# A change to a kernel

A Trainium2 kernel in Tile. Each change is traced through the code before it is run; then its result is given, and at the end why.

## The inputs

From the reference program:

~~~python
D_MODEL = 2048
BATCH = 1
SEQ = 256
DEPTH = 2
HEAD_DIM = 64
MIX_WIDTH = D_MODEL
RW_WIDTH = MIX_WIDTH // 2
AT_WIDTH = MIX_WIDTH - RW_WIDTH
RW_HEADS = RW_WIDTH // HEAD_DIM
AT_HEADS = AT_WIDTH // HEAD_DIM
GQA_GROUP = 4
AT_KV_HEADS = AT_HEADS // GQA_GROUP
KV_WIDTH = AT_KV_HEADS * HEAD_DIM
DECAY_RANK = max(32, int(round(1.8 * D_MODEL ** 0.5 / 32)) * 32)
ICLR_RANK = DECAY_RANK
WINDOW = 128
BLOCK = 128
ROPE_THETA = 10000.0
NORM_EPS = 1e-6
LNX_EPS = 64e-5
RW_SHIFT_WIDTH = 3 * RW_WIDTH + DECAY_RANK + ICLR_RANK
IN_COLS = RW_SHIFT_WIDTH + RW_WIDTH + AT_WIDTH + 2 * KV_WIDTH + AT_WIDTH
kernel_name = "hybrid_rwkv7_swa_sink_encoder"
_drawn_inputs = setup_inputs
def setup_inputs(seed: int = 0) -> dict:
    key = jax.random.key(seed)
    ks = jax.random.split(key, 18)
    f32 = jnp.float32
    nrm = lambda k, shape, s: jax.random.normal(k, shape, f32) * s
    x = nrm(ks[0], (BATCH, SEQ, D_MODEL), 1.0)
    positions = (jnp.arange(SEQ, dtype=jnp.int32)[None, :]
                 + jax.random.randint(ks[1], (BATCH, 1), 0, 1024, dtype=jnp.int32))
    norm_g = 1.0 + nrm(ks[2], (DEPTH, D_MODEL), 0.02)
    w_in = nrm(ks[3], (DEPTH, D_MODEL, IN_COLS), D_MODEL ** -0.5)
    shift_mu = jax.random.uniform(ks[4], (DEPTH, 2, RW_SHIFT_WIDTH), f32, 0.0, 0.5)
    profile = jnp.tile(-6.5 + 5.0 * jnp.linspace(0.0, 1.0, HEAD_DIM, dtype=f32) ** 0.85, RW_HEADS)
    w0 = profile + nrm(ks[5], (DEPTH, 2, RW_WIDTH), 0.1)
    decay_up = nrm(ks[6], (DEPTH, 2, DECAY_RANK, RW_WIDTH), 0.5 * DECAY_RANK ** -0.5)
    a0 = nrm(ks[7], (DEPTH, 2, RW_WIDTH), 0.1)
    iclr_up = nrm(ks[8], (DEPTH, 2, ICLR_RANK, RW_WIDTH), 0.5 * ICLR_RANK ** -0.5)
    k_k = 0.85 + nrm(ks[9], (DEPTH, RW_WIDTH), 0.02)
    k_a = 1.0 + nrm(ks[10], (DEPTH, RW_WIDTH), 0.02)
    r_k = nrm(ks[11], (DEPTH, RW_HEADS, HEAD_DIM), 0.1)
    lnx_g = 1.0 + nrm(ks[12], (DEPTH, RW_WIDTH), 0.02)
    lnx_b = nrm(ks[13], (DEPTH, RW_WIDTH), 0.02)
    sink = nrm(ks[14], (DEPTH, AT_HEADS), 0.5)
    w_out = nrm(ks[15], (DEPTH, MIX_WIDTH, D_MODEL), MIX_WIDTH ** -0.5)
    final_g = 1.0 + nrm(ks[16], (D_MODEL,), 0.02)
    return {"x": x, "positions": positions, "norm_g": norm_g, "w_in": w_in, "shift_mu": shift_mu,
            "w0": w0, "decay_up": decay_up, "a0": a0, "iclr_up": iclr_up, "k_k": k_k, "k_a": k_a,
            "r_k": r_k, "lnx_g": lnx_g, "lnx_b": lnx_b, "sink": sink, "w_out": w_out,
            "final_g": final_g}
def setup_inputs(seed=0):
    import zlib
    import numpy as np
    out = dict(_drawn_inputs(seed))
    spreads = {}
    factors = {'decay_up': 4.253,
     'k_k': 5.065,
     'k_a': 4.067,
     'lnx_g': 4.904,
     'lnx_b': 4.629,
     'sink': 8.0,
     'final_g': 2.905}
    for name, (base, spread) in spreads.items():
        noise = np.random.default_rng([zlib.crc32(name.encode()), seed]).standard_normal(out[name].shape)
        drawn = base * np.exp(spread * noise) if base else spread * noise
        out[name] = jnp.asarray(drawn.astype(out[name].dtype))
    for name, factor in factors.items():
        out[name] = (out[name] * factor).astype(out[name].dtype)
    return out
~~~

## The kernel

This version passes the check below. Parts that the changes do not touch are left out, as marked.

~~~python
from contextlib import ExitStack
import numpy as np
import concourse.bass as bass
import concourse.tile as tile
from concourse import mybir
from concourse._compat import with_exitstack
F32 = mybir.dt.float32
F32R = mybir.dt.float32r
F16 = mybir.dt.float16
BF16 = mybir.dt.bfloat16
U8 = mybir.dt.uint8
I32 = mybir.dt.int32
AF = mybir.ActivationFunctionType
ALU = mybir.AluOpType
AX = mybir.AxisListType
PSUM = bass.MemoryType.PSUM
D = 2048
T = 256
DEPTH = 2
RW = 1024
NKT = D // 128
NP = 8
RANK = 96
NORM_EPS = 1e-6
LNX_EPS = 64e-5
CHUNK = 64
NC = T // CHUNK
DECAY_C = -0.5 * float(np.exp(-0.5))
NEG = -1e30
P_NG, P_MU0, P_MU1, P_KK, P_KA, P_RK, P_LG, P_LB, P_A0 = 0, 16, 42, 68, 76, 84, 92, 100, 108
P_N = 124
NSH = 26
QG0 = 2 + 4 * 8 + 2
GROUPS = 32
STAGE_B = [0, 4, 6, 8, 10, 12, 14, 16, 18, 20, 21, 24, 30, 31]
STAGE_I = [0, 1, 4, 6, 8, 10, 12, 14, 16, 18, 20, 21, 24, 26, 28, 28]
STAGE_P = [9, 9, 10, 23, 26, 26, 27, 31]
ATT = [
    [3, 4, 10, 12, 15, 16, 20, 24, 28, 31],
    [0, 2, 3, 6, 8, 10, 12, 16, 18, 19, 20, 24, 24, 28],
    [0, 1, 13, 13, 16, 16, 17, 20, 21, 23, 24, 27, 31, 31, 31],
]
PRIO_B = 95
PREFETCH = 2
def _layout():
    names = ["ident", "ones", "bones", "cen", "gmf", "gmb"]
    off = {n: 128 * i for i, n in enumerate(names)}
    n = 128 * len(names)
    off["inv"] = n
    off["sgn"] = n + 1
# ... lines 51 to 55 left out
    off["eye"] = n
    return off, n + 64
MAGIC = 12582912.0
PI_IN = 3.1415925
def split_const(v, bits, n):
    parts = []
    rest = float(v)
    for i in range(n):
        q = 2.0 ** (int(np.floor(np.log2(abs(rest)))) - bits + 1)
        p = np.round(rest / q) * q if i < n - 1 else float(np.float32(rest))
        parts.append(float(p))
        rest -= p
    return parts
LEVELS = [1, 2, 4, 8, 16, 32]
C_OFF, C_N = _layout()
C_KEEP = C_OFF["band"]
def make_consts():
    c = np.zeros((128, C_N), np.float32)
    r = np.arange(128)
    blk = (r[:, None] // 64 == r[None, :] // 64).astype(np.float32)
    put = lambda n, v: c.__setitem__((slice(None), slice(C_OFF[n], C_OFF[n] + v.shape[1])), v)
    put("ident", np.eye(128, dtype=np.float32))
    put("ones", np.ones((128, 128), np.float32))
    put("bones", blk)
    put("cen", np.eye(128, dtype=np.float32) - blk / 64.0)
    jj, tt = (r % 64)[:, None], np.arange(64)[None, :]
    put("gmf", np.concatenate([jj < tt, jj <= tt], 1).astype(np.float32))
    put("gmb", np.concatenate([jj > tt, jj >= tt], 1).astype(np.float32))
    band = np.zeros((128, 2, 256), np.float32)
    i, k = r[:, None], r[None, :]
    band[:, 0, 128:] = np.where(k <= i, 0.0, NEG)
    band[:, 1, :128] = np.where(k >= i, 0.0, NEG)
# ... lines 88 to 95 left out
    for li, b in enumerate(LEVELS):
        lo = cols[(cols // b) % 2 == 0]
        up = cols[(cols // b) % 2 == 1]
        m[:, li, 0] = row[:, None] // b == lo[None, :] // b + 1
        m[:, li, 1] = row[:, None] // b == up[None, :] // b - 1
    put("lvl", m.reshape(128, -1))
    put("eye", (row[:, None] == cols[None, :]).astype(np.float32))
    return c
@with_exitstack
def hybrid_trunk_kernel(ctx, tc, xT, wi, wv, wo, par, fing, dup, iup, sink, pos, cst, out):
    nc = tc.nc
    V, A, G, PE, SY = nc.vector, nc.scalar, nc.gpsimd, nc.tensor, nc.sync
    def pool(name, bufs, **kw):
        return ctx.enter_context(tc.tile_pool(name=name, bufs=bufs, **kw))
    ctx.enter_context(tc.manual_schedule(engines={mybir.EngineType.PE}))
    cp = pool("cp", 1)
    wrp = pool("wrp", 3)
    wsp = pool("wsp", 2)
    sp = pool("sp", 1)
    big = pool("big", 4)
    dram = pool("dram", 1, space=bass.MemoryType.DRAM)
    ps_main = pool("ps_main", 2, space=PSUM)
    ps_c = pool("ps_c", 1, space=PSUM)
    ps_w = pool("ps_w", 4, space=PSUM)
    def wbank(name):
        return ps_w.tile([128, 512], F32, tag="w", name=name)
    def st(tag, shape, dt=F32, bufs=1):
        return sp.tile([128, *shape], dt, tag=tag, name=tag, bufs=bufs)
    def pick(t, rows, off, *dims):
        a = t[rows]
        return bass.AP(tensor=a.tensor, offset=a.offset + off, ap=[a.ap[0], *dims])
    every = slice(0, 128)
    half = (slice(0, 64), slice(64, 128))
    NL = len(LEVELS)
    PR = cp.tile([128, DEPTH, P_N], F32, name="PR")
    C = cp.tile([128, C_KEEP], F32, name="C")
    cc = lambda n, w=128: C[:, C_OFF[n] : C_OFF[n] + w]
    ident, ones, bones, cen = (cc(n) for n in ("ident", "ones", "bones", "cen"))
    gm = (cc("gmf"), cc("gmb"))
    def bigt(dt, name):
        return big.tile([128, NKT, T], dt, tag="big", name=name)
    def x_split(XH, XL, x, k, l):
        g = G0[:, k : k + 1] if l == 0 else PR[:, l, P_NG + k : P_NG + k + 1]
        A.activation(XH[:, k, :], x, AF.Copy, scale=g)
        V.scalar_tensor_tensor(XL[:, k, :], x, g, XH[:, k, :].bitcast(F32), op0=ALU.mult, op1=ALU.subtract)
    class Norm:
        def add(self, sums):
            pr = wbank("pr")
            self.rt = rt = st("rt", [2])
            self.dg = st("dg", [2, 128])
            for b in range(2):
                for i, a in enumerate(sums):
                    PE.matmul(pr[:, b : b + 1], a[:, b * 128 : (b + 1) * 128], ones[:, 0:1], start=(i == 0), stop=(i == len(sums) - 1))
            with tc.high_priority(offset=100):
                V.tensor_scalar(rt, pr[:, 0:2], 1.0 / D, NORM_EPS, op0=ALU.mult, op1=ALU.add)
                G.tensor_tensor(rt, rt, mhalf[:, 0:2], op=ALU.pow)
                for b in range(2):
                    V.tensor_scalar(self.dg[:, b, :], ident, rt[:, b : b + 1], None, op0=ALU.mult)
        def spread(self):
            pb = self.pb = wbank("pb")
            for b in range(2):
                PE.matmul(pb[:, b * 128 : (b + 1) * 128], ones, self.dg[:, b, :], start=True, stop=True)
            self.rb = st("rb", [T])
            A.activation(self.rb, pb[:, 0:T], AF.Copy)
    def wload(src):
        raw = wrp.tile([128, 1024], F32, tag="raw", name="raw")
        SY.dma_start(out=raw, in_=src)
        return raw
    def wsplit(raw):
        hi = wsp.tile([128, 1024], F32R, tag="hi", name="hi")
        lo = wsp.tile([128, 1024], F32R, tag="lo", name="lo")
        for i in range(2):
            q = slice(i * 512, (i + 1) * 512)
            A.activation(hi[:, q], raw[:, q], AF.Copy)
            V.tensor_tensor(lo[:, q], raw[:, q], hi[:, q].bitcast(F32), op=ALU.subtract)
        return hi, lo
    def halves(src, first=None):
        return [lambda: wsplit(first if first is not None else wload(src[0])), lambda: wsplit(wload(src[1]))]
    class Stream:
        def __init__(self):
            self.q = []
            self.ready = []
            self.timers = []
        def add(self, load, steps, done=None):
            self.q.append((load, steps, done))
        def later(self, n, fn):
            self.timers.append([n, fn])
        def run(self, n):
            for _ in range(n):
                load, steps, done = self.q[0]
                if not self.ready:
                    self.ready.append(load())
                if len(self.ready) == 1 and len(steps) <= PREFETCH and len(self.q) > 1:
                    self.ready.append(self.q[1][0]())
                steps.pop(0)(self.ready[0])
                if not steps:
                    self.q.pop(0)
                    self.ready.pop(0)
                    if done:
                        done()
                for t in self.timers:
                    t[0] -= 1
                due = [t for t in self.timers if t[0] <= 0]
                self.timers = [t for t in self.timers if t[0] > 0]
                for t in due:
                    t[1]()
    S = Stream()
    def gemm(src, operands, evac, first=None, begin=None):
        box = []
        def step(kk):
            def f(w):
                if not box:
                    box.append(ps_main.tile([128, T], F32, tag="m", name="pm"))
                    if begin:
                        begin()
                pm = box[0]
                rh, rl = operands()
                k = kk % 8
                wh, wl = w[0][:, k * 128 : (k + 1) * 128], w[1][:, k * 128 : (k + 1) * 128]
                PE.matmul(pm, wh, rh[:, kk, :], start=(kk == 0), stop=False)
                PE.matmul(pm, wh, rl[:, kk, :], start=False, stop=False)
                PE.matmul(pm, wl, rh[:, kk, :], start=False, stop=(kk == 15))
            return f
        ld = halves(src, first)
        S.add(ld[0], [step(k) for k in range(8)])
        S.add(ld[1], [step(k) for k in range(8, 16)], lambda: evac(box[0]))
    first_w = wrp.tile([128, 1024], F32, tag="raw", name="raw")
    G0 = cp.tile([128, NKT], F32, name="G0")
    X0 = bigt(F32, "X0")
    SY.dma_start(out=first_w[:, 0:512], in_=wi[0, 0, 0, :, 0:512])
    SY.dma_start(out=G0, in_=par[0, :, P_NG : P_NG + NKT])
    for a, b in ((0, 2), (2, 4), (4, 8), (8, 12), (12, 16)):
        SY.dma_start(out=X0[:, a:b, :], in_=xT[:, a:b, :])
        if a == 0:
            SY.dma_start(out=first_w[:, 512:1024], in_=wi[0, 0, 0, :, 512:1024])
    mhalf = cp.tile([128, 4], F32, name="mhalf")
    V.memset(mhalf, -0.5)
    DP = cp.tile([128, DEPTH, NSH + 8 + 8 + 16], F32, name="DP")
    LV = cp.tile([128, NL, 2, 128], U8, name="LV")
    AB, AL, VB, QB = (cp.tile([128, 2, NC, 128], F16, name=n) for n in ("AB", "AL", "VB", "QB"))
    MSK = cp.tile([128, NC, 64], F16, name="MSK")
    EYE = cp.tile([128, 64], F16, name="EYE")
    band = cp.tile([128, 512], BF16, name="band")
    FG = cp.tile([128, NKT], F32, name="FG")
    SK = cp.tile([128, DEPTH * 16], F32, name="SK")
    COS = cp.tile([128, T], F32, name="COS")
    SIN = cp.tile([128, T], F32, name="SIN")
    def setup():
        posi = st("t1", [T], I32, bufs=3)
        SY.dma_start(out=posi, in_=pos.to_broadcast([128, T]))
        SY.dma_start(out=FG, in_=fing)
        SY.dma_start(out=SK, in_=sink.to_broadcast([128, DEPTH * 16]))
        cin = st("mv", [C_N - C_KEEP], bufs=3)
        SY.dma_start(out=cin, in_=cst[:, C_KEEP:C_N])
        for l in range(DEPTH):
            s = DP[:, l, 0:NSH]
            V.tensor_tensor(s, PR[:, l, P_MU0 : P_MU0 + NSH], PR[:, l, P_MU1 : P_MU1 + NSH], op=ALU.add)
            V.tensor_scalar(s, s, -1.0, 1.0, op0=ALU.mult, op1=ALU.add)
            h = DP[:, l, NSH : NSH + 8]
            V.tensor_scalar(h, PR[:, l, P_KA : P_KA + 8], 0.5, None, op0=ALU.mult)
            V.tensor_scalar(DP[:, l, NSH + 8 : NSH + 16], h, -1.0, 1.0, op0=ALU.mult, op1=ALU.add)
            V.tensor_scalar(DP[:, l, NSH + 16 : NSH + 32], PR[:, l, P_A0 : P_A0 + 16], 0.5, None, op0=ALU.mult)
        V.tensor_scalar(SK, SK, 8.0, None, op0=ALU.mult)
        yield
        ang = st("g", [T], bufs=2)
        nn = st("g", [T], bufs=2)
        V.tensor_copy(ang, posi)
        V.tensor_scalar(ang, ang, C[:, C_OFF["inv"] : C_OFF["inv"] + 1], None, op0=ALU.mult)
        def reduce_by(dst, src, period, bits, shift):
            V.tensor_scalar(nn, src, 1.0 / period, shift, op0=ALU.mult, op1=ALU.add)
            V.tensor_scalar(nn, nn, MAGIC, MAGIC, op0=ALU.add, op1=ALU.subtract)
            cur = src
            for p in split_const(period, bits, 4):
                V.scalar_tensor_tensor(dst, nn, -p, cur, op0=ALU.mult, op1=ALU.add)
                cur = dst
        two_pi = 2.0 * np.pi
        reduce_by(ang, ang, two_pi * 4096.0, 7, 0.0)
        for dst, shift, add in ((SIN, 0.0, 0.0), (COS, 0.25, np.pi / 2)):
            reduce_by(dst, ang, two_pi, 11, shift)
            if add:
                V.tensor_scalar(dst, dst, float(add), None, op0=ALU.add)
            V.tensor_scalar(dst, dst, PI_IN, -PI_IN, op0=ALU.min, op1=ALU.max)
            A.activation(dst, dst, AF.Sin)
        V.tensor_scalar(SIN, SIN, C[:, C_OFF["sgn"] : C_OFF["sgn"] + 1], None, op0=ALU.mult)
        yield
        V.tensor_copy(
            LV.rearrange("p l s (n x) -> p (l s) n x", x=32),
            cin[:, 512 : 512 + 64 * NL].rearrange("p (n x) -> p n x", x=32).unsqueeze(2).to_broadcast([128, 2 * NL, NC, 32]),
        )
        for m in (AL, VB, QB):
            V.memset(m, 0.0)
        V.memset(MSK, 1.0)
        V.memset(MSK[:, :, 0:1], 0.0)
        V.tensor_copy(band, cin[:, 0:512])
        V.tensor_copy(EYE, cin[:, 512 + 64 * NL : 576 + 64 * NL])
        yield
    def window(n, *gens, groups=GROUPS):
        done = 0
        for i in range(groups):
            for g, at in gens:
                for _ in range(at.count(i)):
                    if g.__name__ == "scan_b":
                        with tc.high_priority(offset=PRIO_B):
                            next(g, None)
                    else:
                        next(g, None)
            upto = n * (i + 1) // groups
            S.run(upto - done)
            done = upto
    class Layer:
        pass
    layers = []
    for l in range(DEPTH):
        L = Layer()
        L.xin = layers[-1].xd if layers else xT
        if l + 1 < DEPTH:
            L.xd = dram.tile([128, NKT, T], F32, tag=f"xd{l}", name=f"xd{l}")
        layers.append(L)
    end = Layer()
    def queue_inputs(l):
        L = layers[l]
        prm = lambda o, j: PR[:, l, o + j : o + j + 1]
        dpm = lambda o, j: DP[:, l, o + j : o + j + 1]
        def inproj(ct, evac, **kw):
            gemm(wi[l, ct], lambda: (L.XH, L.XL), evac, **kw)
        def shift_evac(j, place):
            def evac(pm):
                dst = place()
                u = st("u", [T], bufs=2)
                V.tensor_tensor(u, pm, L.norm.rb, op=ALU.mult)
                A.activation(dst, u, AF.Identity, scale=dpm(0, j))
                V.scalar_tensor_tensor(dst[:, 1:T], u[:, 0 : T - 1], prm(P_MU0, j), dst[:, 1:T], op0=ALU.mult, op1=ALU.add)
                V.scalar_tensor_tensor(dst[:, 0 : T - 1], u[:, 1:T], prm(P_MU1, j), dst[:, 0 : T - 1], op0=ALU.mult, op1=ALU.add)
            return evac
        def silu_evac(place):
            def evac(pm):
                g = st("g", [T], bufs=2)
                th = st("g", [T], bufs=2)
                V.tensor_tensor(g, pm, L.norm.rb, op=ALU.mult)
                A.activation(th, g, AF.Tanh, scale=0.5)
                V.scalar_tensor_tensor(place(), th, 1.0, g, op0=ALU.add, op1=ALU.mult)
            return evac
        def new(t, name, tag, bufs):
            def place():
                t[name] = st(tag, [T], bufs=bufs)
                return t[name]
            return place
        def xw_evac(pm):
            t = {}
            shift_evac(24, new(t, "xw", "kr", 4))(pm)
            xw = t["xw"]
            A.activation(xw[0:RANK, :], xw[0:RANK, :], AF.Tanh)
            V.memset(xw[RANK : RANK + 1, :], 1.0)
            L.TW = (st("TW", [T], F32R), st("acc", [T], F32R))
            split(L.TW, xw, RANK + 1)
        def xa_evac(pm):
            t = {}
            shift_evac(25, new(t, "xa", "kr", 4))(pm)
            L.XA = (st("XA", [T], F32R), st("rrot", [T], F32R))
            split(L.XA, t["xa"], RANK)
        def split(hl, x, rows):
            hi, lo = (a[0:rows] for a in hl)
            A.activation(hi, x[0:rows], AF.Copy)
            V.tensor_tensor(lo, x[0:rows], hi.bitcast(F32), op=ALU.subtract)
        if l == 0:
            inproj(0, lambda pm: S.later(16, lambda: xw_evac(pm)), first=first_w)
        else:
            inproj(0, xw_evac)
        inproj(1, xa_evac)
        L.ts = [dict() for _ in range(NP)]
        def ups(p, t):
            def begin():
                for n, src, rows in (("iu", iup, RANK), ("du", dup, RANK + 1)):
                    t[n] = st("g", [2, 128], bufs=2)
                    SY.dma_start(out=t[n][0:rows], in_=src[l, :, :, p * 128 : (p + 1) * 128].rearrange("d r c -> r d c"))
            return begin
        def value_evac(p, t):
            ev = shift_evac(8 + p, new(t, "v", "vg", 8))
            def evac(pm):
                ev(pm)
                for n, rows in (("iu", RANK), ("du", RANK + 1)):
                    raw = t[n]
                    t[n] = (st(n + "h", [2, 128], F32R), st(n, [2, 128], F32R))
                    split(t[n], raw, rows)
            return evac
        for p, t in enumerate(L.ts):
            inproj(2 + 4 * p, shift_evac(p, new(t, "k", "kr", 4)), begin=ups(p, t))
            inproj(3 + 4 * p, value_evac(p, t))
            inproj(4 + 4 * p, shift_evac(16 + p, new(t, "r", "kr", 4)))
            inproj(5 + 4 * p, silu_evac(new(t, "gr", "vg", 8)))
        rope = []
        def rope_evac(place):
            def evac(pm):
                if not rope:
                    rope.extend((st("TW", [T]), st("XA", [T])))
                    V.tensor_tensor(rope[0], COS, L.norm.rb, op=ALU.mult)
                    V.tensor_tensor(rope[1], SIN, L.norm.rb, op=ALU.mult)
                CR, SR = rope
                raw = st("u", [T], bufs=2)
                rot = st("rrot", [T])
                A.activation(raw, pm, AF.Copy)
                for q in range(4):
                    SY.dma_start(out=rot[q * 32 : q * 32 + 32, :], in_=raw[(q ^ 1) * 32 : (q ^ 1) * 32 + 32, :])
                V.tensor_tensor(raw, raw, CR, op=ALU.mult)
                V.tensor_tensor(rot, rot, SR, op=ALU.mult)
                V.tensor_tensor(raw, raw, rot, op=ALU.add)
                hi, lo = place()
                A.activation(hi, raw, AF.Copy)
                V.tensor_tensor(lo, raw, hi.bitcast(F32), op=ALU.subtract)
            return evac
        pvs = []
        def v_step(kk, b):
            def f(w):
                if not pvs:
                    pvs.extend(ps_main.tile([128, T], F32, tag="m", name="pva") for _ in range(2))
                k = kk % 4
                wh, wl = (x[:, k * 256 : (k + 1) * 256] for x in w)
                tb = slice(b * 128, (b + 1) * 128)
                PE.matmul(pvs[b], L.XH[:, kk, tb], wh, start=(kk == 0), stop=False)
                PE.matmul(pvs[b], L.XH[:, kk, tb], wl, start=False, stop=False)
                PE.matmul(pvs[b], L.XL[:, kk, tb], wh, start=False, stop=(kk == 15))
            return f
        def v_evac():
            L.VA = st("VA", [2, 256])
            for b in range(2):
                V.tensor_scalar(L.VA[:, b, :], pvs[b], L.norm.rt[:, b : b + 1], None, op0=ALU.mult)
        for qt in range(4):
            S.add(
                lambda qt=qt: wsplit(wload(wv[l, qt])),
                [v_step(qt * 4 + k, b) for k in range(4) for b in range(2)],
                v_evac if qt == 3 else None,
            )
        def k_place(m):
            def place():
                if m == 0:
                    L.KA = [st("KA", [2, T], F32R), [st(n, [T], F32R) for n in ("kd", "kkr")]]
                return L.KA[0][:, m, :], L.KA[1][m]
            return place
        for m in range(2):
            inproj(2 + 4 * NP + m, rope_evac(k_place(m)))
        L.tq = [dict() for _ in range(8)]
        def q_place(j):
            def place():
                hi = st("kr", [T], F32R, bufs=4)
                lo = st(("iu", "du", "iuh", "duh")[j % 4], [T], F32R)
                L.tq[j]["q"] = (hi, lo)
                return hi, lo
            return place
        for n in ("q0", "q1", "q2", "q3", "g0", "q4", "g1", "q5", "g2", "q6", "g3", "q7", "g4", "g5", "g6", "g7"):
            j = int(n[1])
            if n[0] == "q":
                inproj(QG0 + 2 * j, rope_evac(q_place(j)))
            else:
                inproj(QG0 + 2 * j + 1, silu_evac(new(L.tq[j], "g", "vg", 8)))
    def queue_output(l):
        L = layers[l]
        last = l + 1 == DEPTH
        def tile_of(k):
            xs = []
            def begin():
                xs.append(st("vg", [T], bufs=8))
                SY.dma_start(out=xs[0], in_=L.xin[:, k, :])
            def evac(pm):
                if last and k == 0:
                    L.X2 = bigt(F32, "X2")
                x = L.X2[:, k, :] if last else xs[0]
                V.tensor_tensor(x, pm, xs[0], op=ALU.add)
                to = end if last else layers[l + 1]
                if k == 0:
                    to.norm = Norm()
                    to.acc = st("acc", [T])
                    if not last:
                        to.XH, to.XL = bigt(F32R, "XH"), bigt(F32R, "XL")
                if not last:
                    x_split(to.XH, to.XL, x, k, l + 1)
                    SY.dma_start(out=L.xd[:, k, :], in_=x)
                if k == 0:
                    A.activation(to.acc, x, AF.Square)
                else:
                    sq = st("mf", [T])
                    A.activation(sq, x, AF.Square)
                    if k < NKT - 1:
                        V.tensor_tensor(to.acc, to.acc, sq, op=ALU.add)
                    else:
                        to.sums = [to.acc, sq]
                if last:
                    A.activation(x, x, AF.Identity, scale=FG[:, k : k + 1])
                elif k == NKT - 1:
                    S.later(7, lambda: to.norm.add(to.sums))
                    S.later(14, lambda: to.norm.spread())
            return evac, begin
        for k in range(NKT):
            ev, be = tile_of(k)
            gemm(wo[l, k], lambda: (L.MH, L.ML), ev, begin=be)
    def layer(l):
        L = layers[l]
        prm = lambda o, j: PR[:, l, o + j : o + j + 1]
        dpm = lambda o, j: DP[:, l, o + j : o + j + 1]
        L.MH, L.ML = MH, ML = bigt(F32R, "MH"), bigt(F32R, "ML")
        def mix_split(j, y, g2):
            mf = st("mf", [T])
            V.scalar_tensor_tensor(mf, y, 0.5, g2, op0=ALU.mult, op1=ALU.mult)
            A.activation(MH[:, j, :], mf, AF.Copy)
            V.tensor_tensor(ML[:, j, :], mf, MH[:, j, :].bitcast(F32), op=ALU.subtract)
        order = (list(range(NC)), list(range(NC - 1, -1, -1)))
        cs = lambda c: slice(c * 64, (c + 1) * 64)
        def low_rank(o, w, x):
            PE.matmul(o, w[0], x[0], start=True, stop=False)
            PE.matmul(o, w[0], x[1], start=False, stop=False)
            PE.matmul(o, w[1], x[0], start=False, stop=True)
        def scan_p(p, t):
            K, VV, R, iu, du = t["k"], t["v"], t["r"], t["iu"], t["du"]
            dd = lambda x: x.rearrange("p (d x) -> p d x", d=2)
            two = lambda x: x.unsqueeze(1).to_broadcast([128, 2, T])
            c8 = lambda x: x.rearrange("p (n j) -> p n j", j=64)
            pz = wbank("pz")
            for d in range(2):
                low_rank(pz[:, d * T : (d + 1) * T], [a[0 : RANK + 1, d, :] for a in du], [a[0 : RANK + 1] for a in L.TW])
            LW = st("lw", [2 * T])
            A.activation(LW, pz, AF.Tanh, scale=0.5)
            pa = wbank("pa")
            for d in range(2):
                low_rank(pa[:, d * T : (d + 1) * T], [a[0:RANK, d, :] for a in iu], [a[0:RANK] for a in L.XA])
            TH = st("th", [2 * T])
            for d in range(2):
                A.activation(TH[:, d * T : (d + 1) * T], pa[:, d * T : (d + 1) * T], AF.Tanh, scale=0.5, bias=dpm(NSH + 16, d * 8 + p))
            sq = st("t1", [T], bufs=3)
            A.activation(sq, K, AF.Square, scale=prm(P_KK, p))
            KR = st("kkr", [T])
            A.activation(KR, K, AF.Identity, scale=prm(P_KK, p))
            yield
            pk = wbank("pk")
            PE.matmul(pk[:, 0:T], bones, sq, start=True, stop=True)
            V.tensor_scalar(LW, LW, 1.0, None, op0=ALU.add)
            msk = MSK.rearrange("p c j -> p (c j)")
            for x in (LW[:, 0:T], LW[:, T : 2 * T][:, ::-1]):
                V.tensor_tensor_scan(x, msk, x, 0.0, op0=ALU.mult, op1=ALU.add)
            PP = st("pp", [2, NC, 64])
            IP = st("ip", [2, NC, 64])
            A.activation(PP.rearrange("p d c j -> p (d c j)"), LW, AF.Exp, scale=DECAY_C)
            A.activation(IP.rearrange("p d c j -> p (d c j)"), LW, AF.Exp, scale=-DECAY_C)
            KD = st("kd", [T])
            V.reciprocal(KD, pk[:, 0:T])
            V.scalar_tensor_tensor(KD, KD, 1e24, KR, op0=ALU.min, op1=ALU.mult)
            yield
            MV = st("mv", [2, NC, 2, 64], bufs=3)
            BK = st("bk", [2, NC, 3, 64])
# ... lines 543 to 562 left out
            PC = st("pc", [2, NC], bufs=3)
# ... lines 564 to 575 left out
        def scan_i(p, t):
            VV, BK, MV = t["v"], t["BK"], t["MV"]
            GE = [st(f"ge{h}", [2, NC, 2, 64], bufs=2) for h in range(2)]
# ... lines 579 to 596 left out
            BT = st("bt", [2, 2, 3, 64], bufs=2)
# ... lines 598 to 612 left out
            TC = st("tv", [2, NC * 64], F16)
# ... lines 614 to 620 left out
            for li, b in enumerate(LEVELS):
# ... lines 622 to 634 left out
                QC = st("qc", [2, 128], F16)
# ... lines 636 to 661 left out
            FN = st("q16", [2, NC * 64], F16)
# ... lines 663 to 668 left out
            VF = st("vf", [2, NC * 64])
# ... lines 670 to 680 left out
            SUV = st("suv", [2, NC, 2, 64])
# ... lines 682 to 692 left out
        def scan_b(p, t):
            GE, MV, VF, BT, SUV, PC, bv = (t[n] for n in ("GE", "MV", "VF", "BT", "SUV", "PC", "bv"))
            py = ps_c.tile([128, NC, 64], F32, tag="y", name="py")
            A.activation(py, MSK, AF.Copy, scale=0.0)
            for i in range(NC):
                ci = [order[d][i] for d in range(2)]
                pc = ps_c.tile([128, 3, 2, 64], F32, tag="c", name="pcc")
# ... lines 700 to 703 left out
                RH = st("rh", [2, 64], bufs=2)
# ... lines 705 to 748 left out
        def scans(w):
            gens = []
            for lag, scan, at in ((3, scan_b, STAGE_B), (2, scan_i, STAGE_I), (1, scan_p, STAGE_P)):
                if 0 <= w - lag < NP:
                    gens.append((scan(w - lag, L.ts[w - lag]), at))
            return gens
        def scores(j):
# ... lines 756 to 758 left out
            for h in range(2):
# ... lines 760 to 781 left out
                for q in range(2):
                    V.tensor_scalar(Sc[:, h, q, 0:256], Sc[:, h, q, 0:256], den[:, q : q + 1], None, op0=ALU.mult)
                yield
        def values(j):
            m, g = divmod(j, 4)
            t = L.tq[j]
            PT = []
            for h in range(2):
                ppt = wbank("ppt")
                for kb in range(2):
                    for q in range(2):
                        PE.transpose(ppt[:, kb * 256 + q * 128 : kb * 256 + (q + 1) * 128], t["S"][:, h, q, kb * 128 : (kb + 1) * 128], ident)
                PT.append(st("ip" if h else "pp", [2, 256]))
                A.activation(PT[h].rearrange("p a b -> p (a b)"), ppt, AF.Copy)
                yield
            po = wbank("po")[:, 0:T]
            for h in range(2):
                kv = 2 * m + h
                for kb in range(2):
                    PE.matmul(po[half[h], :], L.VA[:, kb, kv * 64 : (kv + 1) * 64], PT[h][:, kb, :], start=(kb == 0), stop=(kb == 1))
            mix_split(8 + j, po, t["g"])
            yield
        def attend():
            yield from scores(0)
            for j in range(8):
                s, v = scores(j + 1) if j < 7 else iter(()), values(j)
                for _ in range(2):
                    for g in (s, v):
                        if next(g, g) is not g:
                            yield
                next(v)
                yield
        for w in range(NP + 2):
            window(64, *scans(w), *([(setup_, [4, 10])] if l == 0 and w == 0 else []))
        att = attend()
        window(64, *scans(NP + 2), (att, ATT[0]))
        window(64, (att, ATT[1]))
        window(64, (att, ATT[2]))
        for _ in att:
            pass
    queue_inputs(0)
    V.memset(AB, 0.0)
    L0 = layers[0]
    L0.norm = Norm()
    L0.XH, L0.XL = bigt(F32R, "XH"), bigt(F32R, "XL")
    for k in range(NKT):
        x_split(L0.XH, L0.XL, X0[:, k, :], k, 0)
        S.run(1)
        if k == 8:
            SY.dma_start(out=C, in_=cst[:, 0:C_KEEP])
            SY.dma_start(out=PR, in_=par.rearrange("l p n -> p l n"))
    ACC = st("mv", [4 * T], bufs=3)
    for q in range(4):
        x4 = X0[:, 4 * q : 4 * q + 4, :].rearrange("p k t -> p (k t)")
        if q == 0:
            A.activation(ACC, x4, AF.Square)
        else:
            SQ = st("mv", [4 * T], bufs=3)
            A.activation(SQ, x4, AF.Square)
            V.tensor_tensor(ACC, ACC, SQ, op=ALU.add)
    setup_ = setup()
    next(setup_)
    S.later(10, lambda: L0.norm.add([ACC[:, i * T : (i + 1) * T] for i in range(4)]))
    S.later(14, lambda: L0.norm.spread())
    S.run(16)
    for l in range(DEPTH):
        queue_output(l)
        if l + 1 < DEPTH:
            queue_inputs(l + 1)
        layer(l)
        S.run(NKT * 16)
        if l + 1 < DEPTH:
            S.run(32)
    end.norm.add(end.sums)
    end.norm.spread()
    X2 = layers[-1].X2
    for a, b in ((0, 2), (2, 4), (4, 8), (8, 12), (12, 16)):
        x = X2[:, a:b, :]
        V.tensor_tensor(x, x, end.norm.rb.unsqueeze(1).to_broadcast([128, b - a, T]), op=ALU.mult)
        SY.dma_start(out=out[:, a:b, :], in_=x)
_KV_HEADS = 4
def _arrays(x, positions, norm_g, w_in, shift_mu, w0, decay_up, a0, iclr_up, k_k, k_a, r_k, lnx_g, lnx_b, sink, w_out, final_g):
    f = lambda a: np.asarray(a)
    x, w_in, w_out, shift_mu = f(x), f(w_in), f(w_out), f(shift_mu)
    L = w_in.shape[0]
    SH = 3 * RW + 2 * RANK
# ... lines 868 to 873 left out
    for m in range(2):
        for g in range(4):
            at_cols.append(np.concatenate([(8 * m + g) * 64 + np.arange(64), (8 * m + 4 + g) * 64 + np.arange(64)]))
    def tile_of(w, cols):
        t = np.zeros((L, D, 128), w.dtype)
        t[:, :, : len(cols)] = w[:, :, cols]
        return t.reshape(L, 2, 8, 128, 128).transpose(0, 1, 3, 2, 4).reshape(L, 2, 128, 1024)
    tiles = [3 * RW + np.arange(RANK), 3 * RW + RANK + np.arange(RANK)]
    for p in range(NP):
        tiles += [RW + p * 128 + tok, 2 * RW + p * 128 + tok, p * 128 + tok, SH + p * 128 + tok]
    tiles += [k0 + tok, k0 + 128 + tok]
    for j in range(8):
        tiles += [q0 + at_cols[j], g0 + at_cols[j]]
    wi = np.stack([tile_of(w_in, c) for c in tiles], 1)
    wv = w_in[:, :, v0 : v0 + 256].reshape(L, 4, 4, 128, 256).transpose(0, 1, 3, 2, 4).reshape(L, 4, 128, 1024)
    rows = np.concatenate([np.arange(RW)] + [RW + c for c in at_cols])
    wop = w_out[:, rows, :]
    wo = np.stack([tile_of(wop, k * 128 + tok) for k in range(NKT)], 1)
    par = np.zeros((L, 128, P_N), np.float32)
    col = lambda a, n: f(a).reshape(L, n, 128).transpose(0, 2, 1)
# ... lines 894 to 919 left out
def kernel(**inputs):
    import concourse.bacc as bacc
    from concourse.bass_utils import run_bass_kernel_spmd
    arrays = {n: np.ascontiguousarray(a) for n, a in _arrays(**inputs).items()}
    nc = bacc.Bacc("TRN2", target_bir_lowering=False, num_devices=1)
    args = [nc.dram_tensor(n, a.shape, mybir.dt.from_np(a.dtype), kind="ExternalInput").ap() for n, a in arrays.items()]
    out = nc.dram_tensor("out", (128, NKT, T), F32, kind="ExternalOutput").ap()
    with tile.TileContext(nc) as tc:
        hybrid_trunk_kernel(tc, *args, out)
    r = run_bass_kernel_spmd(nc, [arrays], core_ids=[0])
    o = np.asarray(r.results[0]["out"])
    return np.ascontiguousarray(o.transpose(1, 0, 2).reshape(D, T).T).reshape(1, T, D)
~~~

## The check

Each version is built for the chip and then run in the instruction-level simulator with its race detector on. The run must end, and the outputs must be finite and agree with the reference within bounds. A version can fail by a data race, a semaphore race, a deadlock, NaN or inf, wrong values, a read of memory that it has not written, or a refusal by the build. The simulator fills memory that was never written with NaN and refuses most reads of bytes that still belong to an earlier tile. Tile gives a tile its slot at its first write; tiles of one tag take their slots in the order in which the code first writes them, while other ready work may be reordered; a deadlock over slots is found when the kernel is built. The race detector takes semaphore waits and drains, with what follows from them, as order. Queue order serves between TensorE's matmuls and transposes, except in the row-tile case below; on another engine it does not order a compute instruction's write after an earlier compute instruction's read, whatever the distance. It also counts as data races, when nothing orders them, two engines on one PSUM bank and 32-partition quadrant, reads included; two matmuls from different row tiles of one tiling mode into one bank and quadrant; and two Pool instructions in which different Q7 cores both read or both write the same 16 partitions, the cores being counted from each operand's start partition. A wait on an engine's compute instruction covers its earlier compute instructions. Most reads of SBUF or PSUM bytes last written under another tensor's name are refused, padding included.

## Change 1, to the kernel above

~~~diff
--- before.py
+++ after.py
@@ -37,8 +37,8 @@
 STAGE_P = [9, 9, 10, 23, 26, 26, 27, 31]
 ATT = [
     [3, 4, 10, 12, 15, 16, 20, 24, 28, 31],
-    [0, 2, 3, 6, 8, 10, 12, 16, 18, 19, 20, 24, 24, 28],
-    [0, 1, 13, 13, 16, 16, 17, 20, 21, 23, 24, 27, 31, 31, 31],
+    [2, 3, 4, 6, 10, 12, 14, 18, 20, 21, 22, 26, 26, 30],
+    [2, 3, 13, 13, 16, 18, 18, 20, 21, 23, 26, 27, 31, 31, 31],
 ]
 PRIO_B = 95
 PREFETCH = 2
@@ -112,7 +112,7 @@
     wrp = pool("wrp", 3)
     wsp = pool("wsp", 2)
     sp = pool("sp", 1)
-    big = pool("big", 4)
+    big = pool("big", 2)
     dram = pool("dram", 1, space=bass.MemoryType.DRAM)
     ps_main = pool("ps_main", 2, space=PSUM)
     ps_c = pool("ps_c", 1, space=PSUM)
@@ -132,12 +132,14 @@
     cc = lambda n, w=128: C[:, C_OFF[n] : C_OFF[n] + w]
     ident, ones, bones, cen = (cc(n) for n in ("ident", "ones", "bones", "cen"))
     gm = (cc("gmf"), cc("gmb"))
-    def bigt(dt, name):
-        return big.tile([128, NKT, T], dt, tag="big", name=name)
-    def x_split(XH, XL, x, k, l):
+    def bigt(dt, name, parts=2):
+        if parts == 1:
+            return big.tile([128, NKT, T], dt, tag="big", name=name)
+        return big.tile([128, NKT, 2, T], dt, tag="big", name=name)
+    def x_split(X, x, k, l):
         g = G0[:, k : k + 1] if l == 0 else PR[:, l, P_NG + k : P_NG + k + 1]
-        A.activation(XH[:, k, :], x, AF.Copy, scale=g)
-        V.scalar_tensor_tensor(XL[:, k, :], x, g, XH[:, k, :].bitcast(F32), op0=ALU.mult, op1=ALU.subtract)
+        A.activation(X[:, k, 0, :], x, AF.Copy, scale=g)
+        V.scalar_tensor_tensor(X[:, k, 1, :], x, g, X[:, k, 0, :].bitcast(F32), op0=ALU.mult, op1=ALU.subtract)
     class Norm:
         def add(self, sums):
             pr = wbank("pr")
@@ -162,13 +164,10 @@
         SY.dma_start(out=raw, in_=src)
         return raw
     def wsplit(raw):
-        hi = wsp.tile([128, 1024], F32R, tag="hi", name="hi")
-        lo = wsp.tile([128, 1024], F32R, tag="lo", name="lo")
-        for i in range(2):
-            q = slice(i * 512, (i + 1) * 512)
-            A.activation(hi[:, q], raw[:, q], AF.Copy)
-            V.tensor_tensor(lo[:, q], raw[:, q], hi[:, q].bitcast(F32), op=ALU.subtract)
-        return hi, lo
+        w = [wsp.tile([128, 1024], F32R, tag=n, name=n) for n in ("hi", "lo")]
+        A.activation(w[0], raw, AF.Copy)
+        V.tensor_tensor(w[1], raw, w[0].bitcast(F32), op=ALU.subtract)
+        return w
     def halves(src, first=None):
         return [lambda: wsplit(first if first is not None else wload(src[0])), lambda: wsplit(wload(src[1]))]
     class Stream:
@@ -200,28 +199,43 @@
                 for t in due:
                     t[1]()
     S = Stream()
-    def gemm(src, operands, evac, first=None, begin=None):
+    PASSES = [[(0, 0), (0, 1)], [(0, 2)], [(0, 3), (0, 4)], [(0, 5)], [(0, 6), (0, 7)], [(1, 0), (1, 1), (1, 2)], [(1, 3), (1, 4), (1, 5)], [(1, 6), (1, 7)]]
+    def gemm(src, operand, evac, first=None, begin=None, fold=True):
         box = []
-        def step(kk):
+        def step(i):
             def f(w):
                 if not box:
-                    box.append(ps_main.tile([128, T], F32, tag="m", name="pm"))
+                    box.append(ps_main.tile([128, 2 * T], F32, tag="m", name="pm"))
                     if begin:
                         begin()
                 pm = box[0]
-                rh, rl = operands()
-                k = kk % 8
-                wh, wl = w[0][:, k * 128 : (k + 1) * 128], w[1][:, k * 128 : (k + 1) * 128]
-                PE.matmul(pm, wh, rh[:, kk, :], start=(kk == 0), stop=False)
-                PE.matmul(pm, wh, rl[:, kk, :], start=False, stop=False)
-                PE.matmul(pm, wl, rh[:, kk, :], start=False, stop=(kk == 15))
+                x = operand()
+                for low, k in PASSES[i % 8]:
+                    kk = i // 8 * 8 + k
+                    wk = w[low][:, k * 128 : (k + 1) * 128]
+                    if low:
+                        PE.matmul(pm[:, 0:T], wk, x[:, kk, 0, :], start=False, stop=(kk == 15))
+                    else:
+                        PE.matmul(pm, wk, x[:, kk].rearrange("p s t -> p (s t)"), start=(kk == 0), stop=(kk == 15))
             return f
+        def done():
+            pm = box[0]
+            if not fold:
+                evac(pm)
+                return
+            cr = st("u", [T], F32R, bufs=2)
+            A.activation(cr, pm[:, T : 2 * T], AF.Copy)
+            def end():
+                PE.matmul(pm[:, 0:T], identr, cr, start=False, stop=True, skip_group_check=True)
+                evac(pm[:, 0:T])
+            S.later(3, end)
         ld = halves(src, first)
         S.add(ld[0], [step(k) for k in range(8)])
-        S.add(ld[1], [step(k) for k in range(8, 16)], lambda: evac(box[0]))
+        S.add(ld[1], [step(k) for k in range(8, 16)], done)
     first_w = wrp.tile([128, 1024], F32, tag="raw", name="raw")
     G0 = cp.tile([128, NKT], F32, name="G0")
-    X0 = bigt(F32, "X0")
+    X0 = bigt(F32, "X0", 1)
+    identr = cp.tile([128, 128], F32R, name="identr")
     SY.dma_start(out=first_w[:, 0:512], in_=wi[0, 0, 0, :, 0:512])
     SY.dma_start(out=G0, in_=par[0, :, P_NG : P_NG + NKT])
     for a, b in ((0, 2), (2, 4), (4, 8), (8, 12), (12, 16)):
@@ -317,7 +331,7 @@
         prm = lambda o, j: PR[:, l, o + j : o + j + 1]
         dpm = lambda o, j: DP[:, l, o + j : o + j + 1]
         def inproj(ct, evac, **kw):
-            gemm(wi[l, ct], lambda: (L.XH, L.XL), evac, **kw)
+            gemm(wi[l, ct], lambda: L.X, evac, **kw)
         def shift_evac(j, place):
             def evac(pm):
                 dst = place()
@@ -358,7 +372,7 @@
             A.activation(hi, x[0:rows], AF.Copy)
             V.tensor_tensor(lo, x[0:rows], hi.bitcast(F32), op=ALU.subtract)
         if l == 0:
-            inproj(0, lambda pm: S.later(16, lambda: xw_evac(pm)), first=first_w)
+            inproj(0, lambda pm: S.later(12, lambda: xw_evac(pm)), first=first_w)
         else:
             inproj(0, xw_evac)
         inproj(1, xa_evac)
@@ -379,8 +393,8 @@
                     split(t[n], raw, rows)
             return evac
         for p, t in enumerate(L.ts):
-            inproj(2 + 4 * p, shift_evac(p, new(t, "k", "kr", 4)), begin=ups(p, t))
-            inproj(3 + 4 * p, value_evac(p, t))
+            inproj(2 + 4 * p, shift_evac(p, new(t, "k", "kr", 4)))
+            inproj(3 + 4 * p, value_evac(p, t), begin=lambda p=p, t=t: S.later(4, ups(p, t)))
             inproj(4 + 4 * p, shift_evac(16 + p, new(t, "r", "kr", 4)))
             inproj(5 + 4 * p, silu_evac(new(t, "gr", "vg", 8)))
         rope = []
@@ -407,18 +421,19 @@
         def v_step(kk, b):
             def f(w):
                 if not pvs:
-                    pvs.extend(ps_main.tile([128, T], F32, tag="m", name="pva") for _ in range(2))
+                    pvs.append(ps_main.tile([128, 2 * T], F32, tag="m", name="pva"))
                 k = kk % 4
                 wh, wl = (x[:, k * 256 : (k + 1) * 256] for x in w)
-                tb = slice(b * 128, (b + 1) * 128)
-                PE.matmul(pvs[b], L.XH[:, kk, tb], wh, start=(kk == 0), stop=False)
-                PE.matmul(pvs[b], L.XH[:, kk, tb], wl, start=False, stop=False)
-                PE.matmul(pvs[b], L.XL[:, kk, tb], wh, start=False, stop=(kk == 15))
+                xh, xl = (L.X[:, kk, s, b * 128 : (b + 1) * 128] for s in range(2))
+                o = pvs[0][:, b * 256 : (b + 1) * 256]
+                PE.matmul(o, xh, wh, start=(kk == 0 and b == 0), stop=False, skip_group_check=True)
+                PE.matmul(o, xh, wl, start=False, stop=False, skip_group_check=True)
+                PE.matmul(o, xl, wh, start=False, stop=(kk == 15 and b == 1), skip_group_check=True)
             return f
         def v_evac():
             L.VA = st("VA", [2, 256])
             for b in range(2):
-                V.tensor_scalar(L.VA[:, b, :], pvs[b], L.norm.rt[:, b : b + 1], None, op0=ALU.mult)
+                V.tensor_scalar(L.VA[:, b, :], pvs[0][:, b * 256 : (b + 1) * 256], L.norm.rt[:, b : b + 1], None, op0=ALU.mult)
         for qt in range(4):
             S.add(
                 lambda qt=qt: wsplit(wload(wv[l, qt])),
@@ -457,17 +472,18 @@
                 SY.dma_start(out=xs[0], in_=L.xin[:, k, :])
             def evac(pm):
                 if last and k == 0:
-                    L.X2 = bigt(F32, "X2")
+                    L.X2 = bigt(F32, "X2", 1)
                 x = L.X2[:, k, :] if last else xs[0]
-                V.tensor_tensor(x, pm, xs[0], op=ALU.add)
+                V.tensor_tensor(xs[0], pm[:, T : 2 * T], xs[0], op=ALU.add)
+                V.tensor_tensor(x, pm[:, 0:T], xs[0], op=ALU.add)
                 to = end if last else layers[l + 1]
                 if k == 0:
                     to.norm = Norm()
                     to.acc = st("acc", [T])
                     if not last:
-                        to.XH, to.XL = bigt(F32R, "XH"), bigt(F32R, "XL")
+                        to.X = bigt(F32R, "X")
                 if not last:
-                    x_split(to.XH, to.XL, x, k, l + 1)
+                    x_split(to.X, x, k, l + 1)
                     SY.dma_start(out=L.xd[:, k, :], in_=x)
                 if k == 0:
                     A.activation(to.acc, x, AF.Square)
@@ -486,17 +502,17 @@
             return evac, begin
         for k in range(NKT):
             ev, be = tile_of(k)
-            gemm(wo[l, k], lambda: (L.MH, L.ML), ev, begin=be)
+            gemm(wo[l, k], lambda: L.M, ev, begin=be, fold=False)
     def layer(l):
         L = layers[l]
         prm = lambda o, j: PR[:, l, o + j : o + j + 1]
         dpm = lambda o, j: DP[:, l, o + j : o + j + 1]
-        L.MH, L.ML = MH, ML = bigt(F32R, "MH"), bigt(F32R, "ML")
+        L.M = M = bigt(F32R, "M")
         def mix_split(j, y, g2):
             mf = st("mf", [T])
             V.scalar_tensor_tensor(mf, y, 0.5, g2, op0=ALU.mult, op1=ALU.mult)
-            A.activation(MH[:, j, :], mf, AF.Copy)
-            V.tensor_tensor(ML[:, j, :], mf, MH[:, j, :].bitcast(F32), op=ALU.subtract)
+            A.activation(M[:, j, 0, :], mf, AF.Copy)
+            V.tensor_tensor(M[:, j, 1, :], mf, M[:, j, 0, :].bitcast(F32), op=ALU.subtract)
         order = (list(range(NC)), list(range(NC - 1, -1, -1)))
         cs = lambda c: slice(c * 64, (c + 1) * 64)
         def low_rank(o, w, x):
@@ -817,15 +833,16 @@
         window(64, *scans(NP + 2), (att, ATT[0]))
         window(64, (att, ATT[1]))
         window(64, (att, ATT[2]))
+        S.run(4)
         for _ in att:
             pass
     queue_inputs(0)
     V.memset(AB, 0.0)
     L0 = layers[0]
     L0.norm = Norm()
-    L0.XH, L0.XL = bigt(F32R, "XH"), bigt(F32R, "XL")
+    L0.X = bigt(F32R, "X")
     for k in range(NKT):
-        x_split(L0.XH, L0.XL, X0[:, k, :], k, 0)
+        x_split(L0.X, X0[:, k, :], k, 0)
         S.run(1)
         if k == 8:
             SY.dma_start(out=C, in_=cst[:, 0:C_KEEP])
@@ -839,6 +856,7 @@
             SQ = st("mv", [4 * T], bufs=3)
             A.activation(SQ, x4, AF.Square)
             V.tensor_tensor(ACC, ACC, SQ, op=ALU.add)
+    A.activation(identr, ident, AF.Copy)
     setup_ = setup()
     next(setup_)
     S.later(10, lambda: L0.norm.add([ACC[:, i * T : (i + 1) * T] for i in range(4)]))
@@ -849,7 +867,7 @@
         if l + 1 < DEPTH:
             queue_inputs(l + 1)
         layer(l)
-        S.run(NKT * 16)
+        S.run(NKT * 16 - 4)
         if l + 1 < DEPTH:
             S.run(32)
     end.norm.add(end.sums)
~~~

### Trace

1. The diff, in order.
 - `ATT[1]` and `ATT[2]` move attention stages later.
 - `big` goes from 4 to 2 bufs. `bigt` makes `[128, NKT, 2, T]` tiles (32 KiB per partition); `X0` and `X2` keep 16 KiB under the same tag.
 - `x_split` writes halves 0 and 1 of one tile `X`.
 - `wsplit` does one 1024-wide op per engine instead of two.
 - `gemm` gets `PASSES`, a `[128, 2 * T]` PSUM tile on tag "m", a `done` that copies the cross half into a "u" tile, and a fold matmul with `identr` three timer counts later.
 - `identr` is a new 512-byte tile, written after the squares.
 - `xw_evac` is delayed by 12 instead of 16. `ups` moves to the value gemm behind `S.later(4, ...)`.
 - `v_step` puts both `b` blocks in one bank with a single start.
 - The output evac adds both PSUM halves in two ops. `mix_split` writes `M`.
 - `S.run(4)` precedes the attention tail; the output run is 4 shorter. The first loop calls `x_split(L0.X, ...)`.

2. Space. `big` held 4 x 16384 = 65536 bytes and now holds 2 x 32768 = 65536. `identr` adds 512 bytes. PSUM "m" tiles are 512 fp32 = 2048 bytes, one bank each: 2 + 2 + 4 = 8 banks. No growth that matters.

3. Slots of `big`. First writes run X0, X(0), M(0), X(1), M(1), X2. M(0) takes X0's slot after the squares. X(1) is first written at output tile 0's evac, when every layer 0 input matmul is already issued. M(1) begins in window 3 of layer 1, after layer 0's output gemm. X2 follows the layer 1 inputs. No tile waits on one whose readers come later.

4. Does each operand exist when `gemm` reads it? For later layers yes, because X(1) is complete before its inproj steps. The first gemm of layer 0 is interleaved with its producer: `for k in range(NKT): x_split(L0.X, X0[:, k, :], k, 0)` and then `S.run(1)`. The old `step(kk)` read only `rh[:, kk, :]` and `rl[:, kk, :]`, the slices just written.
 - Trip k = 0: `x_split` writes `X[:, 0, 0, :]` and `X[:, 0, 1, :]`. `S.run(1)` pops step 0, and `PASSES[0]` is `[(0, 0), (0, 1)]`. The first entry reads `x[:, 0]`, which is written. The second has kk = 1 and issues `PE.matmul(pm, wk, x[:, kk].rearrange("p s t -> p (s t)"), ...)` on `x[:, 1]`. Its writer is `x_split` at k = 1, traced later.
 - Trip k = 1: step 1 is `[(0, 2)]`, reading `x[:, 2]` before k = 2 writes it.
 - Trip k = 2: step 2 reads `x[:, 3]` and `x[:, 4]`; only 0 to 2 are written.
 - Trip k = 4: step 4 reads `x[:, 6]` and `x[:, 7]`; only 0 to 4 are written.
 - Trip k = 8: step 8 reads `x[:, 8]` and `x[:, 9]`, with 9 unwritten.
 - Trip k = 15: step 15 reads kk 14 and 15, both written.

5. Could something close step 4? Tile derives dependencies from trace order, so a matmul traced before the write of `X[:, 1]` makes that write wait for the read, not the reverse. PE is under `manual_schedule`, which keeps its matmuls in code order. The slot is assigned by the k = 0 write, so no missing slot holds the matmul back. X(0) is the second tile of "big", while X0 still occupies the other slot, so the bytes of `X[:, 1]` have had no earlier tile: they are unwritten, and the simulator holds NaN there. No earlier line writes `L0.X`. The read is certain on any schedule.

6. The fold. `done` runs inside step 16, and its timer of 3 drops to 2 in that same step, so `end` fires at step 18. `identr` is written after the 16 trips and before `S.run(16)`, from `C`, which was loaded at k == 8. So `identr` precedes its first reader. The accumulate finds the bits set, because the first matmul wrote all 512 columns.

7. `xw_evac`. At step 18 `S.later(12, ...)` is appended after the decrement, so it fires at step 30. `spread`, set to 14 after step 16, also fires at step 30 and stands earlier in the list, so `rb` exists. The third "m" tile is needed at step 33. In time.

8. Tag "g", bufs 2. `silu_evac` of the previous pair now runs at step 2 of the k gemm; `ups` runs at step 4 of the value gemm, after it, and the values are split at step 2 of the r gemm. No circular wait.

9. `v_step`. One start clears the whole bank's bits, by the Trainium skill's page "PSUM — Partial Sum Buffer". Block b = 1 then overwrites on its first matmul and adds after that. Its values hold.

10. `ATT`. With the visible yields, `g3` is placed in group 24 of its window and used at 26; `g5` in group 16 and used at 20. `g7` comes two steps into `S.run(4)`, before the last mix. Those four output steps read kk 0 to 5, written by scan_b. Parts of scores are left out, so the count rests on the printed yields.

11. Stop flags. The low passes after the high pass's stop carry no `skip_group_check`. The Trainium skill gives stop no effect on the chip; what the check makes of it is not shown.

12. Weighing. Step 4 is certain and met in the very first gemm's second matmul, before any fold or attention. The unwritten bytes are NaN, but the root and first event is the read of memory never written. The forecast is failure as an uninitialised read, with NaN as the neighbouring way to report it.

Verdict before the run: it reads memory that it has not written, or goes out of bounds (chance of passing: 3 in 100).

### Result

The version read memory that it had not written, or went out of bounds.

~~~text
RuntimeError: Attempt to read data for sbuf tensor X_114 (id: 26) accessed memory that's uninitialized
~~~

## Why change 1 failed

Another version passed the same check. Against the failing version:

~~~diff
--- before.py
+++ after.py
@@ -216,7 +216,7 @@
                     if low:
                         PE.matmul(pm[:, 0:T], wk, x[:, kk, 0, :], start=False, stop=(kk == 15))
                     else:
-                        PE.matmul(pm, wk, x[:, kk].rearrange("p s t -> p (s t)"), start=(kk == 0), stop=(kk == 15))
+                        PE.matmul(pm, wk, x[:, kk].rearrange("p s t -> p (s t)"), start=(kk == 0), stop=False)
             return f
         def done():
             pm = box[0]
@@ -841,10 +841,14 @@
     L0 = layers[0]
     L0.norm = Norm()
     L0.X = bigt(F32R, "X")
-    for k in range(NKT):
-        x_split(L0.X, X0[:, k, :], k, 0)
+    have = 0
+    for i in range(16):
+        need = i // 8 * 8 + 1 + max(k for p in PASSES[: i % 8 + 1] for _, k in p)
+        for k in range(have, need):
+            x_split(L0.X, X0[:, k, :], k, 0)
+        have = need
         S.run(1)
-        if k == 8:
+        if i == 8:
             SY.dma_start(out=C, in_=cst[:, 0:C_KEEP])
             SY.dma_start(out=PR, in_=par.rearrange("l p n -> p l n"))
     ACC = st("mv", [4 * T], bufs=3)
~~~

The rule is the check's: bytes must be written before they are read. In the first loop `x_split(L0.X, X0[:, k, :], k, 0)` fills slice k only, and `S.run(1)` then runs step k.

`PASSES` no longer ties step to slice. Step 0 is `[(0, 0), (0, 1)]`, so its second matmul streams `x[:, 1]` while only slice 0 exists. Steps 1 to 4 and 8 to 12 also run ahead, reading up to slices 2, 4, 5, 7, 9, 10, 12, 13 and 15. The writes come later in the code, so they cannot serve these reads. The message names `X_114` but no instruction; likely it is `L0.X` at that second matmul. In the kernel before the change step kk read only `rh[:, kk, :]` and `rl[:, kk, :]`, just written.

The repair computes `need` and fills slices `have` to `need` before each `S.run(1)`. Recounted, `need` is 2, 3, 5, 6, 8, 8, 8, 8, then 10, 11, 13, 14 and 16 four times. Each covers its step, so the fault is cured, not hidden. The repair also sets `stop=False` on the high passes, which does not bear on which bytes are read.

By the code a chip would be harmed: the matmul would multiply whatever bytes lie there, giving wrong sums (not run).

The trace in hindsight. The forecast was right. Step 4 decided it by running the loop against `PASSES`: trip 0 needs slice 1, trip 4 needs 6 and 7, trip 8 needs 9. Step 5 closed the escape, since a write traced after a read cannot serve it.



The result settles step 5: nothing held the early matmul back. It shows nothing of the values that the later fold and the bank shared by `v_step` give, and the flag doubt of step 11 is not settled by this message.

Step 10's uses of the gates and its writer `scan_b` rest partly on left-out lines.

To carry over. When a change lets one step of a pipelined loop consume more slices than its index, run the first trips where the producer is interleaved and compare the highest slice read with the highest slice written.
